# A change to a kernel

A Trainium2 kernel in Tile for eight cores. Each change is traced through the code before it is run; then its result is given, and at the end why.

## The inputs

From the reference program:

~~~python
D_MODEL = 2048
BATCH = 1
SEQ = 256
DEPTH = 1
HEAD_DIM = 128
GDN_HEADS = 8
MOBA_HEADS = 8
GDN_WIDTH = GDN_HEADS * HEAD_DIM
MOBA_WIDTH = MOBA_HEADS * HEAD_DIM
MIX_WIDTH = GDN_WIDTH + MOBA_WIDTH
CONV_WIDTH = 4
GDN_CHUNK = 64
MOBA_BLOCK = 256
MOBA_TOPK = 3
MOBA_Q_CHUNK = 32
N_GROUPS = 4
EXPERTS_PER_GROUP = 8
N_EXPERTS = N_GROUPS * EXPERTS_PER_GROUP
TOPK_IN_GROUP = 2
D_EXPERT = 512
EXPERT_ROW_BLOCK = 128
RMS_EPS = 1e-6
NEG_INF = -1e30
IN_SPLITS = (GDN_WIDTH, GDN_WIDTH, GDN_WIDTH, GDN_WIDTH, GDN_HEADS, GDN_HEADS, MOBA_WIDTH, MOBA_WIDTH, MOBA_WIDTH)
IN_PROJ_WIDTH = 4 * GDN_WIDTH + 2 * GDN_HEADS + 3 * MOBA_WIDTH
kernel_name = 'hybrid_gdn_moba_hier_moe_block'
~~~

The reference program's inputs, by name, type and shape, before any split over the cores:

~~~text
x: bfloat16 [1, 256, 2048]
norm_mix_w: bfloat16 [1, 2048]
w_in: bfloat16 [1, 2048, 7184]
gdn_conv_w: bfloat16 [1, 4, 3072]
gdn_A_log: bfloat16 [1, 8]
gdn_dt_bias: bfloat16 [1, 8]
gdn_out_norm_w: bfloat16 [1, 128]
moba_out_norm_w: bfloat16 [1, 128]
w_out: bfloat16 [1, 2048, 2048]
norm_ffn_w: bfloat16 [1, 2048]
w_router_group: bfloat16 [1, 2048, 4]
b_router_group: bfloat16 [1, 4]
w_router_expert: bfloat16 [1, 2048, 32]
b_router_expert: bfloat16 [1, 32]
w_expert_gate: bfloat16 [1, 32, 2048, 512]
w_expert_up: bfloat16 [1, 32, 2048, 512]
w_expert_down: bfloat16 [1, 32, 512, 2048]
norm_final_w: bfloat16 [2048]
~~~

## The kernel

This version passes the check below. Parts that the changes do not touch are left out, as marked.

~~~python
import numpy as np
import concourse.bass as bass
import concourse.tile as tile
from concourse import mybir
BF = mybir.dt.bfloat16
F32 = mybir.dt.float32
AL = mybir.AluOpType
AF = mybir.ActivationFunctionType
AX = mybir.AxisListType
W8 = ("core_a", "core_b", "hbm")
EPS = 1e-6
# ... lines 12 to 22 stand in the diff
    }
def kernel(tc, ins, outs):
    nc = tc.nc
    V, A, G, T, S = nc.vector, nc.scalar, nc.gpsimd, nc.tensor, nc.sync
    pid = nc.partition_id()
    tab = np.zeros((8, 128, 2), np.float32)
    for c in range(8):
        tab[c, :, 0] = -(2.0 ** -(c + 1))
        tab[c, :, 1] = (np.arange(128) // 16 == c)
    tab_d = nc.inline_tensor(tab, name="coretab")
    from contextlib import ExitStack
    with ExitStack() as es:
        const = es.enter_context(tc.sbuf_pool(name="const", bufs=1))
        W = es.enter_context(tc.sbuf_pool(name="wexp", bufs=1))
        SLOT = 16384
        lay = {"off": 4 * SLOT}
        def wtile(shape, nm, nbytes):
            t_ = W.tile([128] + shape, BF, name=nm, offset=lay["off"])
            lay["off"] += nbytes
            assert lay["off"] <= 8 * SLOT
            return t_
        def slot_tile(i):
            return W.tile([128, 16, 512], BF, name=f"wsl{i}", offset=(i % 8) * SLOT)
        ps = es.enter_context(tc.psum_pool(name="ps", bufs=2))
        def pt(tag, bufs, dt=F32):
            n = 512 if dt == F32 else 1024
            return ps.tile([128, n], dt, name="ps_" + tag, tag=tag, bufs=bufs)
        pa = lambda dt=F32: pt("a", 2, dt)
        pb = lambda dt=F32: pt("b", 3, dt)
# ... lines 52 to 102 stand in the diff
            src = ins["w_expert_" + ("gate" if nm == "g" else "up")]
            for h in range(2):
                S.dma_start(out=t_[:, 8 * h:8 * h + 8, :],
                            in_=src[0, e, :, :].rearrange("(p k) c -> p k c", k=16)[:, 8 * h:8 * h + 8, :])
            wt[nm, e] = t_
        def load_d(q):
            t_ = slot_tile(len(wt))
            for e in range(4):
# ... lines 111 to 121 stand in the diff
        G.memset(UO[:], 1.0)
        G.affine_select(out=UO[:, 0:128], in_=UO[:, 0:128], compare_op=AL.is_ge, fill=0.0, base=0, pattern=[[1, 128]], channel_multiplier=-1)
        SU = const.tile([128, 128], F32, name="SU")
        G.tensor_tensor(SU[:], UO[:, 0:128], idf[:], AL.subtract)
        SUb = const.tile([128, 128], BF, name="SUb")
        G.tensor_copy(SUb[:], SU[:])
        onesb = const.tile([128, 128], BF, name="onesb")
        G.memset(onesb[:], 1.0)
        SL = const.tile([128, 128], F32, name="SL")
        G.tensor_tensor(SL[:], ones[:], UO[:, 0:128], AL.subtract)
        def same_block(nm, b):
            m = big.tile([128, 128], F32, name=nm)
            n = 128 // b
            G.memset(m[:], 1.0)
            m3 = m[:].rearrange("p (n b) -> p n b", b=b)
            G.affine_select(out=m3, in_=m3, compare_op=AL.is_ge, fill=0.0, base=0, pattern=[[-b, n], [0, b]], channel_multiplier=1)
            G.affine_select(out=m3, in_=m3, compare_op=AL.is_ge, fill=0.0, base=b - 1, pattern=[[b, n], [0, b]], channel_multiplier=-1)
# ... lines 139 to 141 left out
        m64 = same_block("m64", 64)
        d16 = big.tile([128, 128], F32, name="d16")
        G.tensor_tensor(d16[:], m32[:], m16[:], AL.subtract)
        d32 = big.tile([128, 128], F32, name="d32")
        G.tensor_tensor(d32[:], m64[:], m32[:], AL.subtract)
        d64 = big.tile([128, 128], F32, name="d64")
        G.tensor_tensor(d64[:], ones[:], m64[:], AL.subtract)
        epsc = const.tile([128, 1], F32, name="epsc")
        G.memset(epsc[:], EPS)
        lnsc = const.tile([128, 1], F32, name="lnsc")
        G.memset(lnsc[:], float(-0.5 * np.log(128.0)))
        blk4 = const.tile([128, 128], F32, name="blk4")
        G.memset(blk4[:], 1.0)
        b3 = blk4[:].rearrange("p (n b) -> p n b", b=4)
# ... lines 156 to 183 stand in the diff
        A.activation(negA[:], alog[:], AF.Exp)
        V.tensor_scalar(negA[:], negA[:], -1.0, None, AL.mult)
        def rsq(out, in_, scale, bias=None, extra=None):
            A.activation(out, in_, AF.Ln, bias=epsc[:, 0:1], scale=scale)
            if extra is None:
                A.activation(out, out, AF.Exp, scale=-0.5)
# ... lines 190 to 203 stand in the diff
            for kk in range(4):
                k = g * 4 + kk
                for t in range(2):
                    T.transpose(p3[:, kk, t * 128:(t + 1) * 128], xr[t][:, k::16], idb[:])
            for kk in range(4):
# ... lines 209 to 214 stand in the diff
        V.tensor_copy(cwf[:], p_[:, 0:12])
        def bcast_rows(dst_ps, col2, lhs_tmp_name):
            for t in range(2):
                b_ = big.tile([128, 128], F32, name=lhs_tmp_name, tag="bc", bufs=2)
                V.tensor_scalar(b_[:], ones[:], col2[:, t:t + 1], None, AL.mult)
                T.matmul(dst_ps[:, t * 128:(t + 1) * 128], b_[:], idf[:], start=True, stop=True)
        p_ = pc()
        bcast_rows(p_, rstd, "rb")
        rbc = big.tile([128, 256], F32, name="rbc")
        V.tensor_copy(rbc[:], p_[:, 0:256])
        def proj_T(sec):
            p_ = pb()
            for k in range(16):
                T.matmul(p_[:, 0:256], wsec[sec][:, k, :], xhi[:, k, :], start=(k == 0), stop=False)
                T.matmul(p_[:, 0:256], wsec[sec][:, k, :], xlo[:, k, :], start=False, stop=(k == 15))
            return p_
        def proj_N(w, n):
            p_ = pb()
            for t in range(2):
                for k in range(16):
                    for j, xx in enumerate((xhi, xlo)):
# ... lines 236 to 244 stand in the diff
        tmp3 = big.tile([128, 3, 256], F32, name="tmp3")
        sidx = {"q": 0, "k": 1, "v": 2}
        nrm = {}
        def conv_sec(s):
            i = sidx[s]
            p_ = proj_T(s)
            V.tensor_tensor(xpad[:, i, 3:259], p_[:, 0:256], rbc[:], AL.mult)
            V.tensor_scalar(ycv[:, i, :], xpad[:, i, 0:256], cwf[:, i:i + 1], None, AL.mult)
            for j in range(1, 4):
                V.scalar_tensor_tensor(ycv[:, i, :], xpad[:, i, j:j + 256], cwf[:, 3 * j + i:3 * j + i + 1], ycv[:, i, :], AL.mult, AL.add)
            A.activation(tmp3[:, i, :], ycv[:, i, :], AF.Exp, scale=-1.0)
            V.tensor_scalar(tmp3[:, i, :], tmp3[:, i, :], 1.0, None, AL.add)
            V.reciprocal(tmp3[:, i, :], tmp3[:, i, :])
            V.tensor_tensor(sil[:, i, :], ycv[:, i, :], tmp3[:, i, :], AL.mult)
        def l2n(s):
            i = sidx[s]
            sq = big.tile([128, 256], F32, name="sq", tag="sq", bufs=2)
            A.activation(sq[:], sil[:, i, :], AF.Square)
            p_ = pc()
            T.matmul(p_[:, 0:256], ones[:], sq[:], start=True, stop=True)
            rr = big.tile([128, 256], F32, name="rr", tag="rr", bufs=2)
            rsq(rr[:], p_[:, 0:256], 1.0, extra=lnsc[:, 0:1] if s == "q" else None)
            o = big.tile([128, 256], F32, name="n_" + s)
# ... lines 268 to 270 left out
        pab = proj_N(wab, 16)
# ... lines 272 to 275 left out
        V.tensor_tensor(bco[:].rearrange("p (t o) -> p t o", o=1), absb[:, :, bass.ds(pid, 1)], rstd[:].rearrange("p (t o) -> p t o", o=1), AL.mult)
        V.tensor_tensor(aco[:].rearrange("p (t o) -> p t o", o=1), absb[:, :, bass.ds(pid + 8, 1)], rstd[:].rearrange("p (t o) -> p t o", o=1), AL.mult)
        beta = const.tile([128, 2], F32, name="beta")
        A.activation(beta[:], bco[:], AF.Exp, scale=-1.0)
        V.tensor_scalar(beta[:], beta[:], 1.0, None, AL.add)
        V.reciprocal(beta[:], beta[:])
        V.tensor_scalar(aco[:], aco[:], dtbf[:, 0:1], None, AL.add)
# ... lines 283 to 285 left out
        A.activation(sp[:], sp[:], AF.Ln, bias=ones[:, 0:1])
        gco = const.tile([128, 2], F32, name="gco")
        V.scalar_tensor_tensor(gco[:], aco[:], 0.0, sp[:], AL.max, AL.add)
        V.tensor_scalar(gco[:], gco[:], negA[:, 0:1], None, AL.mult)
        pg = pc()
        gb = [big.tile([128, 128], F32, name=f"gb{t}", tag="bc", bufs=2) for t in range(2)]
        for t in range(2):
            V.tensor_scalar(gb[t][:], ones[:], gco[:, t:t + 1], None, AL.mult)
# ... lines 294 to 301 left out
        pbt = pc()
        bcast_rows(pbt, beta, "bb")
        betab = big.tile([128, 256], F32, name="betab")
        A.copy(betab[:], pbt[:, 0:256])
        D1 = big.tile([128, 384], F32, name="D1")
        V.tensor_scalar(D1[:, 0:256], Gs[:, 0:256], Gs[:, 256:257], 0.0, AL.subtract, AL.min)
        V.tensor_scalar(D1[:, 256:384], Gs[:, 128:256], Gs[:, 257:258], 0.0, AL.subtract, AL.min)
        A.activation(D1[:], D1[:], AF.Exp)
        D2 = big.tile([128, 2, 128], F32, name="D2")
        for t in range(2):
            V.tensor_scalar(D2[:, t, :], Gs[:, t * 128:(t + 1) * 128], Gs[:, 256 + t:257 + t], 0.0, AL.subtract, AL.max)
        A.activation(D2[:], D2[:], AF.Exp, scale=-1.0)
# ... lines 314 to 324 left out
        DC = big.tile([128, 2, 128], F32, name="DC")
        for t in range(2):
            V.scalar_tensor_tensor(DC[:, t, :], D2[:, t, :], nbeta[:, t:t + 1], SL[:], AL.mult, AL.mult)
        l2n("k")
        kT = nrm["k"]
        pkk = pc()
        T.matmul(pkk[:, 0:256], kT[:, 0:128], kT[:], start=True, stop=True)
        T.matmul(pkk[:, 256:384], kT[:, 128:256], kT[:, 128:256], start=True, stop=True)
        ST = big.tile([128, 384], F32, name="ST")
        V.tensor_tensor(ST[:], pkk[:, 0:384], DB[:], AL.mult)
        SS = big.tile([128, 2, 128], F32, name="SS")
        V.tensor_tensor(SS[:, 0, :], pkk[:, 0:128], DC[:, 0, :], AL.mult)
        V.tensor_tensor(SS[:, 1, :], pkk[:, 256:384], DC[:, 1, :], AL.mult)
# ... lines 338 to 344 stand in the diff
        stm = {}
        for nm, dm in (("16", d16), ("32", d32), ("64", d64)):
            stm[nm] = two("stm" + nm)
# ... lines 348 to 383 stand in the diff
        qT = nrm["q"]
        pqk = pc()
        T.matmul(pqk[:, 0:256], kT[:, 0:128], qT[:], start=True, stop=True)
        T.matmul(pqk[:, 256:384], kT[:, 128:256], qT[:, 128:256], start=True, stop=True)
        AT = big.tile([128, 384], F32, name="AT")
        V.tensor_tensor(AT[:], pqk[:, 0:384], DA[:], AL.mult)
        conv_sec("v")
        pv = pa()
        Rv = two("Rv")
        for t in range(2):
            T.transpose(pv[:, t * 128:(t + 1) * 128], sil[:, 2, t * 128:(t + 1) * 128], idf[:])
            A.activation(Rv[:, t, :], pv[:, t * 128:(t + 1) * 128], AF.Identity, scale=beta[:, t:t + 1])
        X = two("Xs")
        px = pc()
        T.matmul(px[:, 0:128], PT[:, 0, :], Rv[:, 0, :], start=True, stop=True)
        V.tensor_copy(X[:, 0, :], px[:, 0:128])
        pz = pc()
        T.matmul(pz[:, 0:128], ST[:, 128:256], X[:, 0, :], start=True, stop=True)
        Z = big.tile([128, 128], F32, name="Z")
        V.tensor_tensor(Z[:], pz[:, 0:128], Rv[:, 1, :], AL.add)
        px = pc()
        T.matmul(px[:, 0:128], PT[:, 1, :], Z[:], start=True, stop=True)
        V.tensor_copy(X[:, 1, :], px[:, 0:128])
        po = pc()
        T.matmul(po[:, 0:128], AT[:, 0:128], X[:, 0, :], start=True, stop=True)
        T.matmul(po[:, 128:256], AT[:, 128:256], X[:, 0, :], start=True, stop=False)
        T.matmul(po[:, 128:256], AT[:, 256:384], X[:, 1, :], start=False, stop=True)
        nrstd = const.tile([128, 2], F32, name="nrstd")
        V.tensor_scalar(nrstd[:], rstd[:], -1.0, None, AL.mult)
        pzz = proj_N(wsec["z"], 128)
        sz = two("sz")
        ez = two("ez")
        for t in range(2):
            A.activation(ez[:, t, :], pzz[:, t, :], AF.Exp, scale=nrstd[:, t:t + 1])
        V.tensor_scalar(ez[:], ez[:], 1.0, None, AL.add)
        V.reciprocal(ez[:], ez[:])
        for t in range(2):
            V.scalar_tensor_tensor(sz[:, t, :], pzz[:, t, :], rstd[:, t:t + 1], ez[:, t, :], AL.mult, AL.mult)
        def finish(po_, gate, wcol, nm, rs):
            og = two("og" + nm)
            for t in range(2):
                if gate is not None:
                    V.scalar_tensor_tensor(og[:, t, :], po_[:, t * 128:(t + 1) * 128], rs[:, t:t + 1], gate[:, t, :], AL.mult, AL.mult)
                else:
                    V.tensor_scalar(og[:, t, :], po_[:, t * 128:(t + 1) * 128], rs[:, t:t + 1], None, AL.mult)
# ... lines 429 to 437 stand in the diff
        for t in range(2):
            A.activation(junk[:], po[:, t * 128:(t + 1) * 128], AF.Square, accum_out=sso[:, t:t + 1])
        rso = const.tile([128, 2], F32, name="rso")
        rsq(rso[:], sso[:], 1.0 / 128)
        mine_g = finish(po, sz, gwf, "g", rso)
        mqT = big.tile([128, 256], F32, name="mqT")
        mkT = big.tile([128, 256], F32, name="mkT")
        p_ = proj_T("mq")
        V.tensor_tensor(mqT[:], p_[:, 0:256], rbc[:], AL.mult)
        p_ = proj_T("mk")
        V.tensor_tensor(mkT[:], p_[:, 0:256], rbc[:], AL.mult)
        pmv = proj_N(wsec["mv"], 128)
        mv = two("mv")
        for t in range(2):
            A.activation(mv[:, t, :], pmv[:, t, :], AF.Identity, scale=rstd[:, t:t + 1])
        psc = pc()
# ... lines 454 to 456 left out
        V.scalar_tensor_tensor(sc[:], psc[:, 0:384], float(128 ** -0.5), alb[:], AL.mult, AL.add)
        mx = const.tile([128, 2], F32, name="mx")
        V.tensor_reduce(mx[:, 0:1], sc[:, 0:128], AX.X, AL.max)
        V.tensor_reduce(mx[:, 1:2], sc[:, 128:384], AX.X, AL.max)
        V.tensor_scalar(mx[:], mx[:], -1.0, None, AL.mult)
        sm = const.tile([128, 2], F32, name="sm")
        A.activation(sc[:, 0:128], sc[:, 0:128], AF.Exp, bias=mx[:, 0:1], accum_out=sm[:, 0:1])
        A.activation(sc[:, 128:384], sc[:, 128:384], AF.Exp, bias=mx[:, 1:2], accum_out=sm[:, 1:2])
        ppt = pa()
        for b in range(3):
            T.transpose(ppt[:, b * 128:(b + 1) * 128], sc[:, b * 128:(b + 1) * 128], idf[:])
        scT = big.tile([128, 384], F32, name="scT")
        A.copy(scT[:], ppt[:, 0:384])
        pom = pc()
        T.matmul(pom[:, 0:128], scT[:, 0:128], mv[:, 0, :], start=True, stop=True)
        T.matmul(pom[:, 128:256], scT[:, 128:256], mv[:, 0, :], start=True, stop=False)
        T.matmul(pom[:, 128:256], scT[:, 256:384], mv[:, 1, :], start=False, stop=True)
        ssm = const.tile([128, 2], F32, name="ssm")
        for t in range(2):
            A.activation(junk[:], pom[:, t * 128:(t + 1) * 128], AF.Square, accum_out=ssm[:, t:t + 1])
        V.reciprocal(sm[:], sm[:])
        V.tensor_tensor(ssm[:], ssm[:], sm[:], AL.mult)
        V.tensor_tensor(ssm[:], ssm[:], sm[:], AL.mult)
        rsm = const.tile([128, 2], F32, name="rsm")
        rsq(rsm[:], ssm[:], 1.0 / 128)
        V.tensor_tensor(rsm[:], rsm[:], sm[:], AL.mult)
        mine_m = finish(pom, None, mwf, "m", rsm)
        for e in range(4):
            load_w("g", e)
            load_w("u", e)
        for q in range(4):
# ... lines 488 to 541 stand in the diff
        for t in range(2):
            V.scalar_tensor_tensor(lg[:, t, :], acc[:, t, 0:36], r2[:, t:t + 1], brf[:], AL.mult, AL.add)
        gm = pB.tile([128, 2], F32, name="gm")
        V.tensor_reduce(gm[:], lg[:, :, 0:4], AX.X, AL.max)
        ngm = pB.tile([128, 2], F32, name="ngm")
        V.tensor_scalar(ngm[:], gm[:], -1.0, None, AL.mult)
        gmask = pB.tile([128, 2, 4], F32, name="gmask")
        V.tensor_tensor(gmask[:], lg[:, :, 0:4], gm[:].rearrange("p (t o) -> p t o", o=1).broadcast_to([128, 2, 4]), AL.is_ge)
        V.tensor_scalar(gmask[:], gmask[:], 1.0, 1e30, AL.subtract, AL.mult)
        ge = pB.tile([128, 2, 4], F32, name="ge")
        gs = pB.tile([128, 2], F32, name="gs")
        for t in range(2):
            A.activation(ge[:, t, :], lg[:, t, 0:4], AF.Exp, bias=ngm[:, t:t + 1], accum_out=gs[:, t:t + 1])
        le = pB.tile([128, 2, 32], F32, name="le")
        V.tensor_tensor(le[:].rearrange("p t (g e) -> p t g e", g=4), lg[:, :, 4:36].rearrange("p t (g e) -> p t g e", g=4),
                        gmask[:].rearrange("p t (g o) -> p t g o", o=1).broadcast_to([128, 2, 4, 8]), AL.add)
# ... lines 558 to 563 left out
        V.tensor_tensor(ev[:], le[:, :, bass.ds(pid * 4, 4)], v1.broadcast_to([128, 2, 4]), AL.subtract)
        M = pB.tile([128, 2, 4], F32, name="M")
        V.tensor_tensor(M[:], le[:, :, bass.ds(pid * 4, 4)], top[:, :, 1:2].broadcast_to([128, 2, 4]), AL.is_ge)
        V.tensor_tensor(dv[:].rearrange("p (t o) -> p t o", o=1), top[:, :, 1:2], v1, AL.subtract)
        A.activation(ev[:], ev[:], AF.Exp)
        A.activation(dv[:], dv[:], AF.Exp)
        V.scalar_tensor_tensor(dv[:], dv[:], 1.0, gs[:], AL.add, AL.mult)
        V.reciprocal(dv[:], dv[:])
        gt = pB.tile([128, 2, 4], F32, name="gt")
        V.tensor_tensor(gt[:], ev[:], M[:], AL.mult)
        V.tensor_tensor(gt[:], gt[:], dv[:].rearrange("p (t o) -> p t o", o=1).broadcast_to([128, 2, 4]), AL.mult)
        Mb = pB.tile([128, 2, 4], BF, name="Mb")
        V.tensor_copy(Mb[:], M[:])
        ppos = pc()
        T.matmul(ppos[:, 0:4], SUb[:], Mb[:, 0, :], start=True, stop=False)
        T.matmul(ppos[:, 0:4], SUb[:], Mb[:, 1, :], start=False, stop=True)
        T.matmul(ppos[:, 4:8], SUb[:], Mb[:, 0, :], start=True, stop=False)
# ... lines 581 to 587 stand in the diff
        vhl = pB.tile([128, 2, 10], BF, name="vhl")
        V.tensor_copy(vhl[:, :, 0:5], val[:])
# ... lines 590 to 599 stand in the diff
            for t in range(2):
                T.matmul(psl[:, st * 10:st * 10 + 10], Sel[:, t, st * 128:(st + 1) * 128], vhl[:, t, :], start=(t == 0), stop=(t == 1))
        V.tensor_copy(slv[:].rearrange("p s f -> p (s f)"), psl[:, 0:20])
        V.tensor_tensor(slv[:, :, 0:5], slv[:, :, 0:5], slv[:, :, 5:10], AL.add)
        gsl = pB.tile([128, 2], F32, name="gsl")
        for st in range(2):
            for j in range(2):
# ... lines 607 to 613 stand in the diff
                k = 2 * g + kk
                for t in range(2):
                    T.matmul(p_[:, kk * 256:(kk + 1) * 256], Xall[:, t, k::16], Sel[:, t, :], start=(t == 0), stop=(t == 1))
            for kk in range(2):
                k = 2 * g + kk
                if kk == 0:
                    A.activation(XT[:, k, :], p_[:, kk * 256:(kk + 1) * 256], AF.Identity, scale=nfwf[:, k:k + 1])
                else:
                    V.tensor_scalar(XT[:, k, :], p_[:, kk * 256:(kk + 1) * 256], nfwf[:, k:k + 1], None, AL.mult)
        pst = pa(BF)
        SelT = pB.tile([128, 2, 256], BF, name="SelT")
        for st in range(2):
            for t in range(2):
                T.transpose(pst[:, st * 256 + t * 128:st * 256 + (t + 1) * 128], Sel[:, t, st * 128:(st + 1) * 128], idb[:])
        A.copy(SelT[:].rearrange("p s t -> p (s t)"), pst[:, 0:512])
        hT = pB.tile([128, 4, 256], BF, name="hT")
        for st in range(2):
            pgu = {}
            for nm in ("g", "u"):
                p_ = pb()
                for k in range(16):
                    for j in range(2):
                        e = 2 * st + j
# ... lines 637 to 644 stand in the diff
            V.scalar_tensor_tensor(sg[:], pgu["g"][:], slv[:, st, 0:1], sg[:], AL.mult, AL.mult)
            V.scalar_tensor_tensor(hh[:], pgu["u"][:], slv[:, st, 0:1], sg[:], AL.mult, AL.mult)
            ph = pa(BF)
            for f in range(4):
                T.transpose(ph[:, f * 128:(f + 1) * 128], hh[:, f * 128:(f + 1) * 128], idb[:])
# ... lines 650 to 656 stand in the diff
                p_ = pc()
                for f in range(4):
                    for j in range(2):
                        e = 2 * st + j
                        T.matmul(p_[64 * j:64 * j + 64, :], hT[:, f, 64 * e:64 * e + 64], wt["d", q][:, 4 * e + f, :],
                                 start=(f == 0), stop=(f == 3))
                A.activation(yb[:, st, :], p_[:], AF.Identity, scale=gsl[:, st:st + 1])
            for t in range(2):
                p_ = pb()
                for st in range(2):
                    T.matmul(p_[:], SelT[:, st, t * 128:(t + 1) * 128], yb[:, st, :], start=(st == 0), stop=(st == 1))
                V.tensor_tensor(part[q][:, t, :], p_[:], Rres[:, t, 512 * q:512 * q + 512], AL.add)
            with tc.collective(replica_groups=GROUPS, shared_outs=[red[:]], shared_ins=[part[q][:]], sems=1) as cc:
                cc.remote_dma_broadcast_einops(red[q::4, :], part[q][:], remote_sem=cc.sems[0], reduce="R (S h) t n -> S (h t) n", op=AL.add)
                cc.wait_inc(cc.sems[0], 64, acquire=[red[:]], acquire_for_writing=[part[q][:]])
        ssf = pB.tile([128, 1], F32, name="ssf")
        jf = pB.tile([128, 512], F32, name="jf", tag="usq", bufs=1)
        A.activation(jf[:], red[:], AF.Square, accum_out=ssf[:])
        pf = pc()
# ... lines 676 to 679 left out
        V.scalar_tensor_tensor(fin[:], red[:], rf[:, 0:1], nfin[:], AL.mult, AL.mult)
        with tc.collective(replica_groups=GROUPS, shared_outs=[every[:]], sems=1) as cc:
            cc.remote_dma_broadcast_einops(every[:], fin[:], remote_sem=cc.sems[0], repeat="R p f -> S p R f")
            cc.wait_inc(cc.sems[0], 16, acquire=[every[:]])
        dst = outs[0][0, :, :].rearrange("(r ht) (q n) -> (ht q) r n", r=8, q=4)
        S.dma_start(out=dst[:, 0:4, :], in_=every[:, 0:4, :])
        A.dma_start(out=dst[:, 4:8, :], in_=every[:, 4:8, :])
~~~

## The check

Each version is built for the chip and then run in the instruction-level simulator with its race detector on. The run must end, and the outputs must be finite and agree with the reference within bounds. A version can fail by a data race, a semaphore race, a deadlock, NaN or inf, wrong values, a read of memory that it has not written, or a refusal by the build. The simulator fills memory that was never written with NaN and refuses most reads of bytes that still belong to an earlier tile. Tile gives a tile its slot at its first write; tiles of one tag take their slots in the order in which the code first writes them, while other ready work may be reordered; a deadlock over slots is found when the kernel is built. The race detector takes semaphore waits and drains, with what follows from them, as order. Queue order serves between TensorE's matmuls and transposes, except in the row-tile case below; on another engine it does not order a compute instruction's write after an earlier compute instruction's read, whatever the distance. It also counts as data races, when nothing orders them, two engines on one PSUM bank and 32-partition quadrant, reads included; two matmuls from different row tiles of one tiling mode into one bank and quadrant; and two Pool instructions in which different Q7 cores both read or both write the same 16 partitions, the cores being counted from each operand's start partition. A wait on an engine's compute instruction covers its earlier compute instructions. Most reads of SBUF or PSUM bytes last written under another tensor's name are refused, padding included.

## Change 1, to the kernel above

~~~diff
--- before.py
+++ after.py
@@ -12,11 +12,11 @@
 GROUPS = [list(range(8))]
 def input_shard_spec():
     return {
-        "w_out": (None, None, W8),
+        "w_out": (None, None, ("core_b", "hbm")),
         "gdn_A_log": (None, W8),
         "gdn_dt_bias": (None, W8),
-        "w_router_group": (None, W8, None),
-        "w_router_expert": (None, W8, None),
+        "w_router_group": (None, ("core_b", "hbm"), None),
+        "w_router_expert": (None, ("core_b", "hbm"), None),
         "w_expert_gate": (None, W8, None, None),
         "w_expert_up": (None, W8, None, None),
         "w_expert_down": (None, W8, None, None),
@@ -52,51 +52,55 @@
         pc = lambda dt=F32: pt("c", 3, dt)
         esA = ExitStack()
         big = esA.enter_context(tc.sbuf_pool(name="bigA", bufs=1))
-        xr = [wtile([2048], f"xr{t}", 4096) for t in range(2)]
+        idf = const.tile([128, 128], F32, name="idf")
+        G.memset(idf[:], 1.0)
+        G.affine_select(out=idf[:], in_=idf[:], compare_op=AL.is_equal, fill=0.0, base=0, pattern=[[-1, 128]], channel_multiplier=1)
+        idb = const.tile([128, 128], BF, name="idb")
+        G.tensor_copy(idb[:], idf[:])
+        SL4, SL5, SL6, SL7 = 4 * SLOT, 5 * SLOT, 6 * SLOT, 7 * SLOT
+        def wat(shape, nm, off, dt=BF):
+            return W.tile([128] + shape, dt, name=nm, offset=off)
+        xr = [wat([2048], f"xr{t}", SL6 + 4096 * t) for t in range(2)]
         for t in range(2):
             S.dma_start(out=xr[t][:], in_=ins["x"][0, t * 128:(t + 1) * 128, :])
         wn = const.tile([128, 16], BF, name="wn")
         A.dma_start(out=wn[:], in_=ins["norm_mix_w"][0, :].rearrange("(p k) -> p k", k=16))
+        cw = const.tile([12, 128], BF, name="cw")
+        A.dma_start(out=cw[:], in_=ins["gdn_conv_w"][0, :, :].rearrange("j (s c) -> (j s) c", s=3)[:, bass.ds(pid * 128, 128)])
+        alog = const.tile([128, 1], BF, name="alog")
+        A.dma_start(out=alog[:], in_=ins["gdn_A_log"][0:1, 0:1].broadcast_to([128, 1]))
+        dtb = const.tile([128, 1], BF, name="dtb")
+        A.dma_start(out=dtb[:], in_=ins["gdn_dt_bias"][0:1, 0:1].broadcast_to([128, 1]))
+        A.preload_act_table_set("natural_log_exp_and_others")
         offs = {"k": 1024, "q": 0, "v": 2048, "z": 3072, "mq": 4112, "mk": 5136, "mv": 6160}
+        place = {"k": SL6 + 8192, "q": SL6 + 12288, "mv": SL6, "z": SL6 + 4096, "v": SL4, "mq": SL4 + 8192, "mk": SL4 + 12288}
         wsec = {}
         def load_sec(s):
-            wsec[s] = wtile([16, 128], "w_" + s, 4096)
+            wsec[s] = wat([16, 128], "w_" + s, place[s])
             S.dma_start(
                 out=wsec[s][:],
                 in_=ins["w_in"][0, :, bass.ds(pid * 128 + offs[s], 128)].rearrange("(p k) c -> p k c", k=16))
         load_sec("k")
-        wab = wtile([16, 16], "wab", 512)
+        wab = wat([16, 16], "wab", SL4 + 4096)
         S.dma_start(out=wab[:], in_=ins["w_in"][0, :, 4096:4112].rearrange("(p k) c -> p k c", k=16))
-        for s in ("q", "v", "mq", "mk", "mv", "z"):
+        for s in ("q", "v", "mq", "mk"):
             load_sec(s)
-        cw = const.tile([12, 128], BF, name="cw")
-        A.dma_start(out=cw[:], in_=ins["gdn_conv_w"][0, :, :].rearrange("j (s c) -> (j s) c", s=3)[:, bass.ds(pid * 128, 128)])
         ctab = const.tile([128, 2], F32, name="ctab")
-        A.dma_start(out=ctab[:], in_=tab_d[bass.ds(pid, 1), :, :].rearrange("o p c -> (o p) c"))
-        alog = const.tile([128, 1], BF, name="alog")
-        G.dma_start(out=alog[:], in_=ins["gdn_A_log"][0:1, 0:1].broadcast_to([128, 1]))
-        dtb = const.tile([128, 1], BF, name="dtb")
-        G.dma_start(out=dtb[:], in_=ins["gdn_dt_bias"][0:1, 0:1].broadcast_to([128, 1]))
+        G.dma_start(out=ctab[:], in_=tab_d[bass.ds(pid, 1), :, :].rearrange("o p c -> (o p) c"))
         gw = const.tile([128, 1], BF, name="gw")
         G.dma_start(out=gw[:], in_=ins["gdn_out_norm_w"][0, :].rearrange("(p o) -> p o", o=1))
         mw = const.tile([128, 1], BF, name="mw")
         G.dma_start(out=mw[:], in_=ins["moba_out_norm_w"][0, :].rearrange("(p o) -> p o", o=1))
         nfw = const.tile([128, 16], BF, name="nfw")
         G.dma_start(out=nfw[:], in_=ins["norm_ffn_w"][0, :].rearrange("(p k) -> p k", k=16))
-        nfo = const.tile([128, 2], BF, name="nfo")
-        G.dma_start(out=nfo[:], in_=ins["norm_ffn_w"][0, bass.ds(pid * 256, 256)].rearrange("(k p) -> p k", k=2))
-        wrb = const.tile([128, 2, 36], BF, name="wrb")
-        G.dma_start(out=wrb[:, :, 0:4], in_=ins["w_router_group"][0, :, :].rearrange("(k p) g -> p k g", k=2))
-        G.dma_start(out=wrb[:, :, 4:36], in_=ins["w_router_expert"][0, :, :].rearrange("(k p) g -> p k g", k=2))
+        nfo = const.tile([128, 4], BF, name="nfo")
+        G.dma_start(out=nfo[:], in_=ins["norm_ffn_w"][0, bass.ds((pid % 4) * 512, 512)].rearrange("(k p) -> p k", k=4))
+        wrb = const.tile([128, 4, 36], BF, name="wrb")
+        G.dma_start(out=wrb[:, :, 0:4], in_=ins["w_router_group"][0, :, :].rearrange("(k p) g -> p k g", k=4))
+        G.dma_start(out=wrb[:, :, 4:36], in_=ins["w_router_expert"][0, :, :].rearrange("(k p) g -> p k g", k=4))
         brb = const.tile([128, 36], BF, name="brb")
         G.dma_start(out=brb[:, 0:4], in_=ins["b_router_group"][0:1, :].broadcast_to([128, 4]))
         G.dma_start(out=brb[:, 4:36], in_=ins["b_router_expert"][0:1, :].broadcast_to([128, 32]))
-        xown = const.tile([128, 2, 256], BF, name="xown")
-        S.dma_start(out=xown[:], in_=ins["x"][0, :, bass.ds(pid * 256, 256)].rearrange("(t p) c -> p t c", p=128))
-        wout = const.tile([128, 16, 256], BF, name="wout")
-        S.dma_start(out=wout[:], in_=ins["w_out"][0, :, :].rearrange("(k p) c -> p k c", p=128))
-        nfin = const.tile([128, 512], BF, name="nfin")
-        S.dma_start(out=nfin[:], in_=ins["norm_final_w"][:].rearrange("(o q n) -> o q n", o=1, q=4).broadcast_to([32, 4, 512]))
         wt = {}
         def load_w(nm, e):
             t_ = slot_tile(len(wt))
@@ -111,11 +115,6 @@
                 S.dma_start(out=t_[:, 4 * e:4 * e + 4, :],
                             in_=ins["w_expert_down"][0, e, :, 512 * q:512 * q + 512].rearrange("(k p) c -> p k c", p=128))
             wt["d", q] = t_
-        idf = const.tile([128, 128], F32, name="idf")
-        G.memset(idf[:], 1.0)
-        G.affine_select(out=idf[:], in_=idf[:], compare_op=AL.is_equal, fill=0.0, base=0, pattern=[[-1, 128]], channel_multiplier=1)
-        idb = const.tile([128, 128], BF, name="idb")
-        G.tensor_copy(idb[:], idf[:])
         ones = const.tile([128, 128], F32, name="ones")
         G.memset(ones[:], 1.0)
         UO = const.tile([128, 256], F32, name="UO")
@@ -156,28 +155,25 @@
         G.affine_select(out=b3, in_=b3, compare_op=AL.is_ge, fill=0.0, base=0, pattern=[[-4, 32], [0, 4]], channel_multiplier=1)
         G.affine_select(out=b3, in_=b3, compare_op=AL.is_ge, fill=0.0, base=3, pattern=[[4, 32], [0, 4]], channel_multiplier=-1)
         iota64 = const.tile([128, 64], F32, name="iota64")
-        G.iota(iota64[:], [[1, 64]], base=0, channel_multiplier=0, allow_small_or_imprecise_dtypes=True)
+        G.iota(iota64[:], [[1, 64]], base=1, channel_multiplier=0, allow_small_or_imprecise_dtypes=True)
         alb = big.tile([128, 384], F32, name="alb")
         G.iota(alb[:, 0:128], [[-1, 128]], base=0, channel_multiplier=1, allow_small_or_imprecise_dtypes=True)
         G.iota(alb[:, 128:384], [[-1, 256]], base=128, channel_multiplier=1, allow_small_or_imprecise_dtypes=True)
-        V.tensor_scalar(alb[:], alb[:], ctab[:, 0:1], None, AL.mult)
+        G.tensor_scalar(alb[:], alb[:], ctab[:, 0:1], None, AL.mult)
         G.affine_select(out=alb[:, 0:128], in_=alb[:, 0:128], compare_op=AL.is_ge, fill=-1e30, base=0, pattern=[[-1, 128]], channel_multiplier=1)
         G.affine_select(out=alb[:, 128:384], in_=alb[:, 128:384], compare_op=AL.is_ge, fill=-1e30, base=128, pattern=[[-1, 256]], channel_multiplier=1)
-        A.preload_act_table_set("natural_log_exp_and_others")
         wnf = const.tile([128, 16], F32, name="wnf")
         V.tensor_copy(wnf[:], wn[:])
         gwf = const.tile([128, 1], F32, name="gwf")
-        V.tensor_copy(gwf[:], gw[:])
+        G.tensor_copy(gwf[:], gw[:])
         mwf = const.tile([128, 1], F32, name="mwf")
-        V.tensor_copy(mwf[:], mw[:])
+        G.tensor_copy(mwf[:], mw[:])
         nfwf = const.tile([128, 16], F32, name="nfwf")
-        V.tensor_copy(nfwf[:], nfw[:])
-        nfof = const.tile([128, 2], F32, name="nfof")
-        V.tensor_copy(nfof[:], nfo[:])
-        wrf = const.tile([128, 2, 36], F32, name="wrf")
-        V.tensor_copy(wrf[:], wrb[:])
+        G.tensor_copy(nfwf[:], nfw[:])
+        wrf = const.tile([128, 4, 36], F32, name="wrf")
+        G.tensor_tensor(wrf[:], wrb[:], nfo[:].rearrange("p (k o) -> p k o", o=1).broadcast_to([128, 4, 36]), AL.mult)
         brf = const.tile([128, 36], F32, name="brf")
-        V.tensor_copy(brf[:], brb[:])
+        G.tensor_copy(brf[:], brb[:])
         dtbf = const.tile([128, 1], F32, name="dtbf")
         V.tensor_copy(dtbf[:], dtb[:])
         negA = const.tile([128, 1], F32, name="negA")
@@ -190,14 +186,14 @@
             else:
                 A.activation(out, out, AF.Exp, scale=-0.5, bias=extra)
         ssx = const.tile([128, 2], F32, name="ssx")
-        junkA = wtile([2048], "junkA", 4096)
+        junkA = wat([2048], "junkA", 0)
         A.activation(junkA[:], xr[0][:], AF.Square, accum_out=ssx[:, 0:1])
-        junkV = wtile([2048], "junkV", 4096)
+        junkV = wat([2048], "junkV", 4096)
         V.tensor_tensor_reduce(junkV[:], xr[1][:], xr[1][:], 1.0, 0.0, AL.mult, AL.add, ssx[:, 1:2])
         rstd = const.tile([128, 2], F32, name="rstd")
         rsq(rstd[:], ssx[:], 1.0 / 2048)
-        xhi = wtile([16, 256], "xhi", 8192)
-        xlo = wtile([16, 256], "xlo", 8192)
+        xhi = wat([16, 256], "xhi", SL5)
+        xlo = wat([16, 256], "xlo", SL5 + 8192)
         for g in range(4):
             p_ = pa(BF)
             p3 = p_[:].rearrange("p (k t) -> p k t", k=4)
@@ -209,6 +205,14 @@
                 k = g * 4 + kk
                 A.activation(xhi[:, k, :], p3[:, kk, :], AF.Identity, scale=wnf[:, k:k + 1])
                 V.scalar_tensor_tensor(xlo[:, k, :], p3[:, kk, :], wnf[:, k:k + 1], xhi[:, k, :], AL.mult, AL.subtract)
+        for s in ("mv", "z"):
+            load_sec(s)
+        xown = const.tile([128, 512], BF, name="xown")
+        S.dma_start(out=xown[:], in_=ins["x"][0, :, :].rearrange("(p h) (q n) -> h q p n", h=2, q=4)[bass.ds(pid // 4, 1), bass.ds(pid % 4, 1), :, :].rearrange("h q p n -> (h q p) n"))
+        wout = wat([16, 512], "wout", SL7)
+        S.dma_start(out=wout[:], in_=ins["w_out"][0, :, :].rearrange("(k p) c -> p k c", p=128))
+        nfin = const.tile([128, 512], BF, name="nfin")
+        S.dma_start(out=nfin[:], in_=ins["norm_final_w"][:].rearrange("(o q n) -> o q n", o=1, q=4).broadcast_to([32, 4, 512]))
         p_ = pa(BF)
         T.transpose(p_[:, 0:12], cw[:], idb[0:12, 0:12])
         cwf = const.tile([128, 12], F32, name="cwf")
@@ -236,9 +240,7 @@
                         T.matmul(p_[:, t * n:(t + 1) * n], xx[:, k, t * 128:(t + 1) * 128], w[:, k, :],
                                  start=(k == 0 and j == 0), stop=(k == 15 and j == 1))
             return p_[:, 0:2 * n].rearrange("p (t n) -> p t n", t=2)
-        xpad = W.tile([128, 3, 259], F32, name="xpad", offset=lay["off"])
-        lay["off"] += 3136
-        assert lay["off"] <= 8 * SLOT
+        xpad = wat([3, 259], "xpad", SL4 + 4608, F32)
         G.memset(xpad[:, :, 0:3], 0.0)
         ycv = big.tile([128, 3, 256], F32, name="ycv")
         sil = big.tile([128, 3, 256], F32, name="sil")
@@ -338,7 +340,7 @@
         STd = [ST[:, 0:128], ST[:, 256:384]]
         def two(nm, tag=None, bufs=1):
             return big.tile([128, 2, 128], F32, name=nm, tag=tag or nm, bufs=bufs)
-        s1, s1t, p1, p1t = two("s1", "sn", 2), two("s1t", "snt", 2), two("p1", "P", 2), two("p1t", "PT", 2)
+        s1, s1t, p1t = two("s1", "sn", 2), two("s1t", "snt", 2), two("p1t", "PT", 2)
         for b in range(2):
             V.tensor_tensor(s1[:, b, :], SS[:, b, :], m16[:], AL.mult)
             V.tensor_tensor(s1t[:, b, :], STd[b], m16[:], AL.mult)
@@ -348,36 +350,40 @@
             for b in range(2):
                 G.tensor_tensor(stm[nm][:, b, :], STd[b], dm[:], AL.mult)
         for b in range(2):
-            G.tensor_tensor(p1[:, b, :], s1[:, b, :], idf[:], AL.add)
-            G.tensor_tensor(p1t[:, b, :], s1t[:, b, :], idf[:], AL.add)
+            V.tensor_tensor(p1t[:, b, :], s1t[:, b, :], idf[:], AL.add)
         def mm2(lhsT, rhs):
             p_ = pc()
             for b in range(2):
                 T.matmul(p_[:, b * 128:(b + 1) * 128], lhsT[:, b, :], rhs[:, b, :], start=True, stop=True)
             return p_[:, 0:256].rearrange("p (b n) -> p b n", b=2)
-        cur, curt, P, PT = s1, s1t, p1, p1t
+        def flip2(m, nm):
+            p_ = pc()
+            for b in range(2):
+                T.transpose(p_[:, b * 128:(b + 1) * 128], m[:, b, :], idf[:])
+            o = two(nm, "P", 2)
+            A.copy(o[:].rearrange("p b n -> p (b n)"), p_[:, 0:256])
+            return o
+        cur, curt, PT = s1, s1t, p1t
         for lev in range(3):
-            q_, qt_ = mm2(curt, cur), mm2(cur, curt)
-            n_, nt_ = two(f"s{lev}n", "sn", 2), two(f"s{lev}nt", "snt", 2)
+            q_ = mm2(curt, cur)
+            n_ = two(f"s{lev}n", "sn", 2)
             V.tensor_copy(n_[:], q_)
-            A.copy(nt_[:], qt_)
-            x_, xt_ = mm2(nt_, P), mm2(n_, PT)
-            P2, PT2 = two(f"P{lev}", "P", 2), two(f"PT{lev}", "PT", 2)
-            V.tensor_tensor(P2[:], x_, P[:], AL.add)
+            if lev < 2:
+                qt_ = mm2(cur, curt)
+                nt_ = two(f"s{lev}nt", "snt", 2)
+                A.copy(nt_[:], qt_)
+            xt_ = mm2(n_, PT)
+            PT2 = two(f"PT{lev}", "PT", 2)
             V.tensor_tensor(PT2[:], xt_, PT[:], AL.add)
-            cur, curt, P, PT = n_, nt_, P2, PT2
+            cur, curt, PT = n_, nt_, PT2
         for nm in ("16", "32", "64"):
+            P = flip2(PT, "P" + nm)
             y_ = mm2(stm[nm], P)
             Y = two("Y" + nm, "Y", 2)
             A.copy(Y[:], y_)
             xt_ = mm2(Y, PT)
             PT2 = two("DT" + nm, "PT", 2)
             V.tensor_tensor(PT2[:], xt_, PT[:], AL.add)
-            if nm != "64":
-                x_ = mm2(PT, Y)
-                P2 = two("D" + nm, "P", 2)
-                V.tensor_tensor(P2[:], x_, P[:], AL.add)
-                P = P2
             PT = PT2
         conv_sec("q")
         l2n("q")
@@ -429,9 +435,13 @@
             pt_ = pa()
             for t in range(2):
                 T.transpose(pt_[:, t * 128:(t + 1) * 128], og[:, t, :], idf[:])
-            mine = const.tile([128, 2, 256], BF, name="mine" + nm)
-            A.activation(mine[:, 0, :], pt_[:, 0:256], AF.Identity, scale=wcol[:, 0:1])
-            V.scalar_tensor_tensor(mine[:, 1, :], pt_[:, 0:256], wcol[:, 0:1], mine[:, 0, :], AL.mult, AL.subtract)
+            mine = const.tile([128, 2, 4, 2, 128], BF, name="mine" + nm)
+            src = pt_[:, 0:256].rearrange("p (t h) -> p h t", h=2)
+            A.activation(mine[:, :, 0, 0, :], src, AF.Identity, scale=wcol[:, 0:1])
+            V.scalar_tensor_tensor(mine[:, :, 0, 1, :], src, wcol[:, 0:1], mine[:, :, 0, 0, :], AL.mult, AL.subtract)
+            for h in range(2):
+                V.tensor_copy(mine[:, h, 1:4, :, :].rearrange("p q h t -> p q (h t)"),
+                              mine[:, h, 0:1, :, :].rearrange("p q h t -> p q (h t)").broadcast_to([128, 3, 256]))
             return mine
         sso = const.tile([128, 2], F32, name="sso")
         junk = big.tile([128, 128], F32, name="junk", tag="junk", bufs=2)
@@ -488,54 +498,43 @@
             load_d(q)
         esA.close()
         pB = es.enter_context(tc.sbuf_pool(name="bigB", bufs=1, reuse_waits="tile"))
-        mixm = pB.tile([128, 8, 512], BF, name="mixm")
-        mixg = pB.tile([128, 8, 512], BF, name="mixg")
-        Lall = pB.tile([128, 8, 74], F32, name="Lall")
+        mix = {nm: pB.tile([128, 8, 2, 128], BF, name="mix" + nm) for nm in ("g", "m")}
+        Lall = pB.tile([128, 8, 37], F32, name="Lall")
         Xall = pB.tile([128, 2, 2048], BF, name="Xall")
-        with tc.collective(replica_groups=GROUPS, shared_outs=[mixm[:], mixg[:], Lall[:], Xall[:]], sems=4) as cc:
-            cc.remote_dma_broadcast_einops(mixm[:], mine_m[:].rearrange("p h t -> p (h t)"), remote_sem=cc.sems[0], repeat="R p f -> S p R f")
-            cc.wait_inc(cc.sems[0], 16, acquire=[mixm[:]])
-            cc.remote_dma_broadcast_einops(mixg[:], mine_g[:].rearrange("p h t -> p (h t)"), remote_sem=cc.sems[1], repeat="R p f -> S p R f")
-            cc.wait_inc(cc.sems[1], 16, acquire=[mixg[:]])
-            pu = [pb(), pb()]
-            for src, base in ((mixm, 8), (mixg, 0)):
+        with tc.collective(replica_groups=GROUPS, shared_outs=[mix["g"][:], mix["m"][:], Lall[:], Xall[:]], sems=4) as cc:
+            for i, (nm, mine) in enumerate((("g", mine_g), ("m", mine_m))):
+                cc.remote_dma_broadcast_einops(mix[nm][:].rearrange("p r h t -> p r (h t)"), mine[:].rearrange("p a q h t -> p (a q) (h t)"),
+                                               remote_sem=cc.sems[i], rearrange="R p S f -> S p R f")
+                cc.wait_inc(cc.sems[i], 16, acquire=[mix[nm][:]])
+            pu = pb()
+            for nm, base in (("g", 0), ("m", 8)):
                 for r in range(8):
                     for h in range(2):
-                        for ct in range(2):
-                            T.matmul(pu[ct][:, 0:256], wout[:, base + r, ct * 128:(ct + 1) * 128],
-                                     src[:, r, h * 256:(h + 1) * 256],
-                                     start=(base == 8 and r == 0 and h == 0), stop=False)
-            for ct in range(2):
-                for t in range(2):
-                    T.matmul(pu[ct][:, t * 128:(t + 1) * 128], xown[:, t, ct * 128:(ct + 1) * 128], idb[:],
-                             start=False, stop=(t == 1))
-            uT = pB.tile([128, 2, 256], F32, name="uT")
-            xw = pB.tile([128, 2, 256], F32, name="xw")
-            usq = pB.tile([128, 2, 256], F32, name="usq")
-            for ct in range(2):
-                V.tensor_copy(uT[:, ct, :], pu[ct][:, 0:256])
-                A.activation(xw[:, ct, :], pu[ct][:, 0:256], AF.Identity, scale=nfof[:, ct:ct + 1])
-                A.activation(usq[:, ct, :], pu[ct][:, 0:256], AF.Square)
+                        T.matmul(pu[:], mix[nm][:, r, h, :], wout[:, base + r, :],
+                                 start=(base == 0 and r == 0 and h == 0), stop=(base == 8 and r == 7 and h == 1))
+            u = pB.tile([128, 512], F32, name="u", tag="u", bufs=1)
+            uT = pB.tile([128, 4, 128], F32, name="uT")
+            usq = pB.tile([128, 512], F32, name="usq", tag="usq", bufs=1)
+            V.tensor_tensor(u[:], pu[:], xown[:], AL.add)
+            Lmine = pB.tile([128, 37], F32, name="Lmine")
+            pxt = pa()
+            for ct in range(4):
+                T.transpose(pxt[:, ct * 128:(ct + 1) * 128], u[:, ct * 128:(ct + 1) * 128], idf[:])
+            V.tensor_copy(uT[:, 0:2, :].rearrange("p k t -> p (k t)"), pxt[:, 0:256])
+            A.copy(uT[:, 2:4, :].rearrange("p k t -> p (k t)"), pxt[:, 256:512])
+            A.activation(usq[:], u[:], AF.Square, accum_out=Lmine[:, 36:37])
             prt = pc()
-            for t in range(2):
-                for ct in range(2):
-                    T.matmul(prt[:, 37 * t:37 * t + 36], xw[:, ct, t::2], wrf[:, ct, :], start=(ct == 0), stop=(ct == 1))
-                for ct in range(2):
-                    T.matmul(prt[:, 37 * t + 36:37 * t + 37], usq[:, ct, t::2], ones[:, 0:1], start=(ct == 0), stop=(ct == 1))
-            Lmine = pB.tile([128, 74], F32, name="Lmine")
-            V.tensor_copy(Lmine[:], prt[:, 0:74])
-            pxt = pa()
-            for t in range(2):
-                for ct in range(2):
-                    T.transpose(pxt[:, t * 256 + ct * 128:t * 256 + (ct + 1) * 128], uT[:, ct, t::2], idf[:])
-            Xmine = pB.tile([128, 2, 256], BF, name="Xmine", tag="part0")
-            A.copy(Xmine[:].rearrange("p t c -> p (t c)"), pxt[:])
+            for ct in range(4):
+                T.matmul(prt[:, 0:36], uT[:, ct, :], wrf[:, ct, :], start=(ct == 0), stop=(ct == 3))
+            V.tensor_copy(Lmine[:, 0:36], prt[:, 0:36])
+            Xmine = pB.tile([128, 512], BF, name="Xmine", tag="part0")
+            G.tensor_copy(Xmine[:], u[:])
             cc.remote_dma_broadcast_einops(Lall[:], Lmine[:], remote_sem=cc.sems[2], repeat="R p f -> S p R f")
             cc.wait_inc(cc.sems[2], 16, acquire=[Lall[:]])
-            cc.remote_dma_broadcast_einops(Xall[:], Xmine[:], remote_sem=cc.sems[3], repeat="R p t c -> S p t (R c)")
+            cc.remote_dma_broadcast_einops(Xall[:].rearrange("p t (q c) -> p (t q) c", q=4), Xmine[:], remote_sem=cc.sems[3], repeat="R p c -> S p R c")
             cc.wait_inc(cc.sems[3], 16, acquire=[Xall[:]])
         acc = pB.tile([128, 2, 37], F32, name="acc")
-        V.tensor_reduce(acc[:].rearrange("p t f -> p (t f)"), Lall[:].rearrange("p r f -> p f r"), AX.X, AL.add)
+        V.tensor_reduce(acc[:], Lall[:].rearrange("p (t r) f -> p t f r", t=2), AX.X, AL.add)
         r2 = pB.tile([128, 2], F32, name="r2")
         rsq(r2[:].rearrange("p (t o) -> p t o", o=1), acc[:, :, 36:37], 1.0 / 2048)
         lg = pB.tile([128, 2, 36], F32, name="lg")
@@ -581,7 +580,7 @@
         T.matmul(ppos[:, 4:8], SUb[:], Mb[:, 1, :], start=False, stop=False)
         T.matmul(ppos[:, 4:8], idb[:], Mb[:, 0, :], start=False, stop=True)
         pos = pB.tile([128, 2, 4], F32, name="pos")
-        V.tensor_copy(pos[:].rearrange("p t e -> p (t e)"), ppos[:, 0:8])
+        V.scalar_tensor_tensor(pos[:].rearrange("p t e -> p (t e)"), ppos[:, 0:8], 1.0, M[:].rearrange("p t e -> p (t e)"), AL.add, AL.mult)
         val = pB.tile([128, 2, 5], F32, name="val")
         V.tensor_copy(val[:, :, 0:1], r2[:].rearrange("p (t o) -> p t o", o=1))
         V.tensor_copy(val[:, :, 1:5], gt[:])
@@ -590,10 +589,12 @@
         V.tensor_tensor(vhl[:, :, 5:10], val[:], vhl[:, :, 0:5], AL.subtract)
         Sel = pB.tile([128, 2, 256], BF, name="Sel")
         for t in range(2):
-            for e in range(4):
-                V.tensor_scalar(Sel[:, t, 64 * e:64 * e + 64], iota64[:], pos[:, t, e:e + 1], M[:, t, e:e + 1], AL.is_equal, AL.mult)
+            V.tensor_tensor(Sel[:, t, :].rearrange("p (e s) -> p e s", e=4),
+                            iota64[:].rearrange("p (o s) -> p o s", o=1).broadcast_to([128, 4, 64]),
+                            pos[:, t, :].rearrange("p (e o) -> p e o", o=1).broadcast_to([128, 4, 64]), AL.is_equal)
         Rres = pB.tile([128, 2, 2048], BF, name="Rres")
-        V.tensor_scalar(Rres[:], Xall[:], ctab[:, 1:2], None, AL.mult)
+        for t in range(2):
+            G.tensor_scalar(Rres[:, t, :], Xall[:, t, :], ctab[:, 1:2], None, AL.mult)
         slv = pB.tile([128, 2, 10], F32, name="slv")
         psl = pc()
         for st in range(2):
@@ -607,7 +608,7 @@
                 V.tensor_copy(gsl[64 * j:64 * j + 64, st:st + 1], slv[64 * j:64 * j + 64, st, 1 + 2 * st + j:2 + 2 * st + j])
         nrs = pB.tile([128, 2], F32, name="nrs")
         V.tensor_scalar(nrs[:].rearrange("p (s o) -> p s o", o=1), slv[:, :, 0:1], -1.0, None, AL.mult)
-        XT = pB.tile([128, 16, 256], BF, name="XT", tag="mixm")
+        XT = pB.tile([128, 16, 256], BF, name="XT")
         for g in range(8):
             p_ = pb()
             for kk in range(2):
@@ -637,8 +638,8 @@
                         T.matmul(p_[64 * j:64 * j + 64, :], XT[:, k, 64 * e:64 * e + 64], wt[nm, e][:, k, :],
                                  start=(k == 0), stop=(k == 15))
                 pgu[nm] = p_
-            sg = pB.tile([128, 512], F32, name="sg", tag="uT", bufs=1)
-            hh = pB.tile([128, 512], BF, name="hh", tag="xw", bufs=1)
+            sg = pB.tile([128, 512], F32, name="sg", tag="u", bufs=1)
+            hh = pB.tile([128, 512], BF, name="hh", tag="hh", bufs=1)
             A.activation(sg[:], pgu["g"][:], AF.Exp, scale=nrs[:, st:st + 1])
             V.tensor_scalar(sg[:], sg[:], 1.0, None, AL.add)
             V.reciprocal(sg[:], sg[:])
@@ -650,7 +651,7 @@
             V.tensor_copy(hT[:, :, st * 128:(st + 1) * 128], ph[:, 0:512].rearrange("p (f s) -> p f s", f=4))
         part = [pB.tile([128, 2, 512], BF, name=f"part{q}") for q in range(4)]
         red = pB.tile([128, 512], BF, name="red")
-        every = pB.tile([128, 8, 512], BF, name="every", tag="mixg")
+        every = pB.tile([128, 8, 512], BF, name="every", tag="Xall")
         for q in range(4):
             yb = pB.tile([128, 2, 512], BF, name="yb", tag="yb", bufs=2)
             for st in range(2):
~~~

### Trace

1. Hunks in order.
 - Shard spec: `w_out` and the routers go from eight-way to four-way.
 - Early loads: `idf`/`idb` move up. `wat` places W tiles at fixed offsets in slots 4 to 7. `cw`, `alog`, `dtb` load on A and `ctab` on G. `nfo`, `wrb` become four blocks wide.
 - `iota64` starts at 1. Several casts and the `alb` scale move to G; `wrf` absorbs `nfo`.
 - `junkA`, `junkV` go to slot 0; `xhi`, `xlo` to slot 5; `mv`, `z` over `xr`; `wout` to slot 7; `xpad` to slot 4.
 - Inverse: only `PT` is carried; `flip2` makes `P`.
 - `mine` becomes [128,2,4,2,128]. The mix exchange, output projection, router and Xall gather are rewritten.
 - `pos`, `Sel`, `Rres` are rewritten; pB tags of `XT`, `sg`, `hh`, `every` change.

2. Shards. With W8 row-major, core index = 4·a + 2·b + hbm, so ("core_b","hbm") gives shard `pid % 4`. `nfo` reads from `(pid % 4) * 512`. `xown` takes h = `pid // 4`, q = `pid % 4`: token 2p+h, columns 512q to 512q+511. Core 0 has even tokens and quarter 0, core 5 odd tokens and quarter 1, core 7 odd and quarter 3. Weights, norm and residual name the same quarter.

3. Slot bytes. Slot 4: `v` 0–4095, `wab` 4096–4607, `xpad` 4608 + 3·259·4 = 7716, `mq` 8192–12287, `mk` 12288–16383. Slot 5: `xhi` and `xlo`, 8192 each. Slot 6: `xr` 0–8191, `k` 8192, `q` 12288; `mv` covers `xr[0]`, `z` covers `xr[1]`. Slot 7: `wout` is 16·512·2 = 16384. Nothing live at the same time overlaps.

4. Can `mv` or `z` overwrite `xr` too early? `xr` readers are the A Square, the V reduce and `T.transpose(..., xr[t][:, k::16], ...)`, all written before `load_sec("mv")`. Tile releases a tile after all its accessors, so the DMAs wait for those three engines. `proj_N(wsec["mv"],128)` and the `z` projection then read bytes written under their own names.

5. Slot 7 in the weight loads. `slot_tile(len(wt))` gives g0 0, u0 1, g1 2, u1 3, g2 4, u2 5, g3 6, u3 7, and d0 to d3 slots 0 to 3. u3's load is written before the `pu` matmuls that read `wout`. Does this clobber or deadlock? u3's first write needs `wout` released, that is, the 32 `pu` matmuls finished. Those need `wout` (an earlier S load) and `mix`, made from `mine`; none needs u3, and d0 waits only on g0's expert readers. u3's own reader, the expert loop, comes later. The waits form a chain with no cycle.

6. `junkA`/`junkV` occupy slot 0 bytes 0–8191, and g0 follows them in the code. The junk writes need only `xr`; neither junk tile is read. g0 waits for their release.

7. Inverse, tags with two buffers. "sn": s1, s0n, s1n (slot of s1, last read by level 0's `qt_`), s2n (slot of s0n, last read at level 1). "snt": s1t, s0nt, s1nt; at lev 2 `nt_` keeps its old binding and is never read again. "PT": p1t, PT0, PT1, PT2, DT16, DT32, DT64; each new one follows the last reader of the one two back. "P": P16, P32, P64. No first write waits on its own consumer.

8. Is the algebra kept? The old form had P2 = P + PY and PT2 = PT + YᵀPT, whose transposes agree; in the first three levels the factors are powers of one matrix and commute. `flip2` transposes `PT` per block with fp32 data and fp32 `idf` into an fp32 PSUM tile, copied out by A. Values stay, up to rounding.

9. `mine`. `src` views PSUM as p h t with token 2t+h. Slot q=0 gets hi and lo, then V copies [128,3,256] from a step-0 source into q 1 to 3, disjoint bytes. All 2048 elements are written before the send. A and V both read the `pt_` bank; Tile serialises two engines on one bank.

10. Exchange. The view `p (a q) (h t)` has S = 4a+q, so receiver S gets token half S//4, matching `pid // 4`. Destination [128,8,256] per sender head matches `mix`. The wait stays at 16 with one semaphore per transfer. The Trainium skill does not say what this helper's `rearrange` form increments; no printed line contradicts 16.

11. Projection. `mix[nm][:, r, h, :]` is [128,128], `wout[:, base + r, :]` [128,512], so the output fills one bank. `start` is true only at g, r=0, h=0; `stop` at m, r=7, h=1. The Trainium skill's PSUM page gives for an accumulation chain a first matmul that clears and the rest without; this group has that form. V adds `xown` from SBUF, only one PSUM input.

12. Router. Four fp32 transposes fill `pxt`; the V and A copies share its bank and are serialised. `uT[:, ct, :]` column ct·128+p pairs with `wrf[p, ct]`. `Lmine` 0:36 comes from V and 36 from A's accumulator, so all 37 are written. Lall's `(t r)` with t=2 sums senders 0–3 and 4–7: token 2p+t. Xall's `(t q)` puts core 5 at t=1, columns 512–1023. These agree with step 2.

13. Selection. `pos` = (ppos+1)·M: a chosen token in place 0 gets 1, place 63 gets 64, an unchosen one 0. `iota64` runs 1 to 64, so zero never matches. `Sel` has all 2·4·64 columns written. No printed use of `iota64` expects the old base.

14. Engines on G: `alb`, casts, `wrf`, `Rres` and `Xmine` all have SBUF operands starting at partition 0, so each Q7 core keeps its own partitions. None touches PSUM, which the Trainium skill forbids to GpSimd.

15. pB tags. `sg` reuses `u` (2048 bytes), whose readers are the transposes, the Square and `Xmine`, all before. `every` and `Xall` are both 8192 bytes; `Xall` is last read by `Rres` and the XT matmuls, before any `part`. Could a peer write `every` early? Its `shared_outs` entry goes through the collective's readiness, after the slot is acquired. Space: XT gains 8192, the two mixes drop 8192, Lall and `xw` shrink; const loses 8192 of `wout` and gains 6144 of `mine`. No growth.

16. Weighing: no printed line gives a certain fault. The riskiest new access is u3's load over `wout`, closed by the release after the `pu` matmuls. The remaining doubt is the helper's new `rearrange` form and its count of 16. A pass is forecast.

Verdict before the run: it passes the check (chance of passing: 75 in 100).

### Result

The version passed the check.

## Why change 1 passed

A near version deadlocked:

~~~text
concourse.bass_interp.DeadlockException: Deadlock detected!
Tile junkA_238 (needed by I-239, InstActivation from kernel.py::196) is waiting for a slot of tag 'offset=73728 bytes=4096 bufs=1 align_bytes=32' of pool 'wexp' (bufs=1); all of that tag's slots are held by w_mq_139.
Tile junkV_240 (needed by I-241, InstCustomDveAnt from kernel.py::198) is waiting for a slot of tag 'offset=77824 bytes=4096 bufs=1 align_bytes=32' of pool 'wexp' (bufs=1); all of that tag's slots are held by w_mk_141.
[cut]
~~~

From that version to this one (the hunks that bear on the fault; 3 others are left out):

~~~diff
--- before.py
+++ after.py
@@ -193,7 +187,7 @@
                 A.activation(out, out, AF.Exp, scale=-0.5, bias=extra)
         ssx = const.tile([128, 2], F32, name="ssx")
-        junkA = wat([2048], "junkA", SL4 + 8192)
+        junkA = wat([2048], "junkA", 0)
         A.activation(junkA[:], xr[0][:], AF.Square, accum_out=ssx[:, 0:1])
-        junkV = wat([2048], "junkV", SL4 + 12288)
+        junkV = wat([2048], "junkV", 4096)
         V.tensor_tensor_reduce(junkV[:], xr[1][:], xr[1][:], 1.0, 0.0, AL.mult, AL.add, ssx[:, 1:2])
         rstd = const.tile([128, 2], F32, name="rstd")
~~~

The place where it could most easily have broken is the scratch of the two squaring instructions. Each W tile is placed at a fixed offset with one buffer, so a later tile at the same offset waits until the earlier one's last use has finished.

The near version put `junkA` at `SL4 + 8192` and `junkV` at `SL4 + 12288`: 65536 + 8192 = 73728 and 77824, the offsets in the message. `load_sec("mq")` and `load_sec("mk")` had written there first, so the message names `w_mq` and `w_mk` as holders. Their only printed readers are the late `proj_T("mq")` and `proj_T("mk")`. Those need a `pb` bank out of three, and tiles of that tag are first written in code order; the earlier `proj_T` calls for k, q and v each hold one until `V.tensor_tensor(xpad[:, i, 3:259], p_[:, 0:256], rbc[:], AL.mult)`, and `rbc` comes from `rstd`, from `ssx`, from the two junk instructions. The cycle closes. The message gives the two waits; the rest of the chain is read from the code.

Here `junkA = wat([2048], "junkA", 0)` and `junkV` at 4096 are the first tenants, and slot 0's next tenant, g0, is written later. Tile finds such a deadlock while building.

On a chip. No chip run of this version is shown, and a pass in the simulator leaves that open.

The trace in hindsight. Step 6 decided it: the junk tiles are first in slot 0, need only `xr`, and g0 follows. It never put the danger as a question, and step 16 ranked u3 over `wout` as riskiest, while the printed deadlock lay in the junk placement.



Step 2 assumed the row-major core order, which no printed line fixes; the pass settles it for the simulator. Step 10 left the count of 16 open: a `rearrange=` push adds 2 from each of 8 senders, so 16 is right. Of slots 4 to 7, step 5 checked slot 7 only; the tenants of slots 4 to 6 followed by g2, u2 and g3 were not traced, and the pass settles them for the build.

To carry over. When a tile is placed by hand at a fixed offset, check which tile is first written there earlier in the code, and whether that tile's last use depends on the new tile's own instruction.
